# A change to a kernel

A Trainium2 kernel in Tile. Each change is traced through the code before it is run; then its result is given, and at the end why.

## The inputs

From the reference program:

~~~python
D_MODEL = 2048
BATCH = 1
SEQ = 1024
DEPTH = 1
ATT_HEAD_DIM = D_MODEL // 16
ATT_HEADS = 8
ATT_KV_HEADS = 2
ATT_WIDTH = ATT_HEADS * ATT_HEAD_DIM
ATT_KV_WIDTH = ATT_KV_HEADS * ATT_HEAD_DIM
WINDOW = 128
ATT_BLOCK = 128
ROPE_THETA = 10000.0
M_HEADS = 4
M_V_DIM = D_MODEL // 8
M_QK_DIM = M_V_DIM // 2
M_WIDTH = M_HEADS * M_V_DIM
M_QK_WIDTH = M_HEADS * M_QK_DIM
M_CHUNK = 64
MIX_WIDTH = ATT_WIDTH + M_WIDTH
IN_SIZES = (ATT_WIDTH, ATT_KV_WIDTH, ATT_KV_WIDTH, M_QK_WIDTH, M_QK_WIDTH, M_WIDTH, M_WIDTH, 4 * M_HEADS)
IN_WIDTH = ATT_WIDTH + 2 * ATT_KV_WIDTH + 2 * M_QK_WIDTH + 2 * M_WIDTH + 4 * M_HEADS
N_EXPERTS = 16
EXPERT_FF = D_MODEL // 2
CAPACITY_FACTOR = 2
EPS = 1e-6
kernel_name = "hymba_style_swa_mlstm_ec_moe_encoder"
_drawn_inputs = setup_inputs
def setup_inputs(seed: int = 0) -> dict:
    key = jax.random.key(seed)
    ks = jax.random.split(key, 16)
    f32 = jnp.float32
    nrm = lambda k, shape, scale: jax.random.normal(k, shape, f32) * scale
    f_bias = jnp.linspace(3.0, 6.0, M_HEADS, dtype=f32)
    gate_noise = nrm(ks[5], (DEPTH, 4, M_HEADS), 0.1)
    b_gates = gate_noise + jnp.stack([jnp.zeros((M_HEADS,), f32), jnp.zeros((M_HEADS,), f32), f_bias, f_bias])[None]
    return {
        "x": nrm(ks[0], (BATCH, SEQ, D_MODEL), 1.0),
        "c": nrm(ks[1], (BATCH, D_MODEL), 1.0),
        "w_ada": nrm(ks[2], (DEPTH, D_MODEL, 6 * D_MODEL), 0.5 * D_MODEL ** -0.5),
        "b_ada": nrm(ks[3], (DEPTH, 6 * D_MODEL), 0.01),
        "w_in": nrm(ks[4], (DEPTH, D_MODEL, IN_WIDTH), D_MODEL ** -0.5),
        "b_gates": b_gates,
        "q_gain": 1.0 + nrm(ks[6], (DEPTH, ATT_HEAD_DIM), 0.1),
        "k_gain": 1.0 + nrm(ks[7], (DEPTH, ATT_HEAD_DIM), 0.1),
        "sink": nrm(ks[8], (DEPTH, ATT_HEADS), 1.0),
        "m_gain": 1.0 + nrm(ks[9], (DEPTH, M_WIDTH), 0.1),
        "w_out": nrm(ks[10], (DEPTH, MIX_WIDTH, D_MODEL), MIX_WIDTH ** -0.5),
        "w_router": nrm(ks[11], (DEPTH, D_MODEL, N_EXPERTS), D_MODEL ** -0.5),
        "w_gate": nrm(ks[12], (DEPTH, N_EXPERTS, D_MODEL, EXPERT_FF), D_MODEL ** -0.5),
        "w_up": nrm(ks[13], (DEPTH, N_EXPERTS, D_MODEL, EXPERT_FF), D_MODEL ** -0.5),
        "w_down": nrm(ks[14], (DEPTH, N_EXPERTS, EXPERT_FF, D_MODEL), EXPERT_FF ** -0.5),
    }
def setup_inputs(seed=0):
    import zlib
    import numpy as np
    out = dict(_drawn_inputs(seed))
    spreads = {}
    factors = {'b_ada': 5.603, 'q_gain': 8.0, 'k_gain': 8.0, 'sink': 8.0, 'm_gain': 4.556}
    for name, (base, spread) in spreads.items():
        noise = np.random.default_rng([zlib.crc32(name.encode()), seed]).standard_normal(out[name].shape)
        drawn = base * np.exp(spread * noise) if base else spread * noise
        out[name] = __import__('jax').numpy.asarray(drawn.astype(out[name].dtype))
    for name, factor in factors.items():
        out[name] = (out[name] * factor).astype(out[name].dtype)
    return out
~~~

## The kernel

This version passes the check below. Parts that the changes do not touch are left out, as marked.

~~~python
import math
from contextlib import ExitStack
import numpy as np
import concourse.bass as bass
import concourse.tile as tile
from concourse import mybir
from concourse._compat import with_exitstack
F32 = mybir.dt.float32
F32R = mybir.dt.float32r
BF = mybir.dt.bfloat16
I32 = mybir.dt.int32
AF = mybir.ActivationFunctionType
OP = mybir.AluOpType
AX = mybir.AxisListType
PSUM = bass.MemoryType.PSUM
D = 2048
S = 1024
DH = 128
KT = D // 128
NT = S // 128
IN_W = 4624
AQ, AK, AV, MQ, MK, MV, MO, MG = 0, 1024, 1280, 1536, 2048, 2560, 3584, 4608
EPS = 1e-6
QSCALE = DH ** -0.5
BIG = 1e30
def _dram(nc, name, shape, dt=F32):
    return nc.dram_tensor(name, shape, dt, kind="Internal").ap()
def view(ap, offset, dims):
    return bass.AP(tensor=ap.tensor, offset=ap.offset + offset, ap=dims)
class Filler:
    def __init__(self):
        self.queue = []
    def add(self, gen):
        self.queue.append(gen)
    def step(self, n=1):
        while n and self.queue:
            try:
                next(self.queue[0])
                n -= 1
            except StopIteration:
                self.queue.pop(0)
    def drain(self):
        while self.queue:
            self.step()
@with_exitstack
def tile_kernel(ctx: ExitStack, tc: tile.TileContext, x, c, w_ada, b_ada, w_in, b_gates, q_gain, k_gain, sink,
# ... lines 47 to 51 left out
    w_ada, w_in, w_out, w_router = (t.rearrange("l a b -> (l a) b") for t in (w_ada, w_in, w_out, w_router))
    w_gate, w_up, w_down = (t.rearrange("l e a b -> (l e) a b") for t in (w_gate, w_up, w_down))
    qT_d = _dram(nc, "qT_d", (8, 128, S))
    kT_d = _dram(nc, "kT_d", (2, 128, S))
    v_d = _dram(nc, "v_d", (2, 128, NT, DH))
# ... lines 57 to 61 left out
    gate_d = _dram(nc, "gate_d", (16, S))
# ... lines 63 to 70 left out
    consts = ctx.enter_context(tc.tile_pool(name="consts", bufs=1))
    wp_cm = tc.tile_pool(name="wp", bufs=3)
    wp = wp_cm.__enter__()
    psA = ctx.enter_context(tc.tile_pool(name="psA", bufs=4, space=PSUM))
    psB = ctx.enter_context(tc.tile_pool(name="psB", bufs=2, space=PSUM))
    def rsqrt(dst, src, tmp):
        nc.vector.reciprocal(tmp, src)
        nc.scalar.activation(dst, tmp, AF.Sqrt)
        nc.vector.tensor_mul(tmp, dst, dst)
        nc.vector.tensor_mul(tmp, tmp, src)
        nc.vector.tensor_scalar(tmp, tmp, -0.5, 1.5, op0=OP.mult, op1=OP.add)
        nc.vector.tensor_mul(dst, dst, tmp)
    def bank(tag="s", pool=None, dt=F32):
        pool = pool or (psA if tag == "acc" else psB)
        return pool.tile([128, 512], dt, name=tag, tag=tag)
    ident = consts.tile([128, 128], F32, name="ident")
    nc.scalar.dma_start(ident, ident_in)
    ones = consts.tile([128, 128], F32, name="ones")
    nc.vector.memset(ones, 1.0)
    cols = consts.tile([128, 106], F32, name="cols")
    b_col = cols[:, 0:96]
    sc1p = consts.tile([128, 16], F32, name="sc1p")
    sh1 = consts.tile([128, 16], F32, name="sh1")
    csil = consts.tile([128, 16], F32, name="csil")
    qg = consts.tile([128, 1], F32, name="qg")
    kg = consts.tile([128, 1], F32, name="kg")
    mean = consts.tile([128, 128], F32, name="mean")
    nc.vector.memset(mean, 1.0 / DH)
    epsc = consts.tile([128, 1], F32, name="epsc")
    nc.vector.memset(epsc, EPS)
    gb = consts.tile([128, 1], F32, name="gb")
# ... lines 102 to 104 left out
    maskA = consts.tile([128, 384], F32, name="maskA")
    nc.scalar.dma_start(maskA, near)
    sinkb = consts.tile([128, 8], F32, name="sinkb")
    nc.scalar.dma_start(sinkb, view(sink, 0, [[0, 128], [1, 8]]))
    with tc.tile_pool(name="init", bufs=1, side="right") as ip:
        craw = ip.tile([128, 16], F32, name="craw")
        nc.scalar.dma_start(craw, view(c, 0, [[16, 128], [1, 16]]))
        ce = ip.tile([128, 16], F32, name="ce")
        nc.scalar.activation(ce, craw, AF.Exp, scale=-1.0)
# ... lines 114 to 116 left out
        rows = ip.tile([106, 128], F32, name="rows")
# ... lines 118 to 125 left out
        nc.vector.tensor_copy(kg, cols[:, 97:98])
    ada_fill, att_fill = Filler(), Filler()
    hp = tc.tile_pool(name="hp", bufs=1)
    hpool = hp.__enter__()
    hh = [hpool.tile([128, 2, S], F32R, name=f"hh{i}") for i in range(8)]
    hl = [hpool.tile([128, 2, S], F32R, name=f"hl{i}") for i in range(8)]
    def ada_unit(pool, u, rows_at_once, eng):
        acc = pool.tile([128, 512], F32, name="ada_acc", bufs=1)
        for j0 in range(0, 16, rows_at_once):
            t = pool.tile([128, rows_at_once, 512], F32, name="ada_w")
# ... lines 136 to 144 left out
        yield acc
    def ada_col(pool, u, dst, bcol, plus, rows_at_once, eng):
        acc = None
        for acc in ada_unit(pool, u, rows_at_once, eng):
            if acc is None:
                yield
        ps = bank("t")
        for b in range(4):
            nc.tensor.matmul(ps[:, b:b + 1], acc[:, b * 128:(b + 1) * 128], ones[:, 0:1], start=True, stop=True)
        nc.vector.scalar_tensor_tensor(dst, ps[:, 0:4], plus, bcol, op0=OP.add, op1=OP.add)
        yield
    def ada_row(pool, u, rows_at_once, eng):
        acc = None
        bias = pool.tile([1, 512], F32, name="ada_b", bufs=1)
        eng.dma_start(bias, b_ada[:, u * 512:(u + 1) * 512])
        for acc in ada_unit(pool, u, rows_at_once, eng):
            if acc is None:
                yield
        ps = bank("t")
        nc.tensor.matmul(ps[0:1], ones[:, 0:1], acc, start=True, stop=True)
        row = pool.tile([1, 512], F32, name="ada_r", bufs=1)
        nc.vector.tensor_add(row, ps[0:1], bias)
        eng.dma_start(view(mod_d, (u - 8) * 512, [[512, 1], [1, 512]]), row)
        yield
    ap_cm = tc.tile_pool(name="adap", bufs=2)
    ap = ap_cm.__enter__()
    bp_cm = tc.tile_pool(name="bias", bufs=1)
    bp = bp_cm.__enter__()
    with tc.tile_pool(name="xp", bufs=1, side="right") as xp:
        def x_pair(g):
            xt = [xp.tile([128, D], F32, name="xt", tag="xt", bufs=3) for _ in range(2)]
            dg = [xp.tile([128, 128], F32, name="dg", tag="dg", bufs=4) for _ in range(2)]
            for i in range(2):
                r = (2 * g + i) * 128
                nc.sync.dma_start(xt[i], x[r:r + 128, :])
                sq = bank("acc")
                ss = xp.tile([128, 8], F32, name="ss", tag="ss", bufs=4)
                for q in range(4):
                    nc.scalar.activation(sq, xt[i][:, q * 512:(q + 1) * 512], AF.Square, accum_out=ss[:, q:q + 1])
                nc.vector.tensor_reduce(ss[:, 4:5], ss[:, 0:4], axis=AX.X, op=OP.add)
                nc.vector.tensor_scalar(ss[:, 5:6], ss[:, 4:5], 1.0 / D, EPS, op0=OP.mult, op1=OP.add)
                rsqrt(ss[:, 6:7], ss[:, 5:6], ss[:, 7:8])
                nc.vector.tensor_scalar(dg[i], ident, ss[:, 6:7], None, op0=OP.mult)
            for kk in range(8):
                ps = bank("s" if kk % 2 else "t")
                for j in range(2):
                    for i in range(2):
                        k = 2 * kk + j
                        nc.tensor.matmul(ps[:, j * 256 + i * 128:j * 256 + (i + 1) * 128],
                                         xt[i][:, k * 128:(k + 1) * 128], dg[i], start=True, stop=True)
                p3 = ps.rearrange("p (j n) -> p j n", j=2)
                dst = hh[kk][:, :, g * 256:(g + 1) * 256]
                nc.scalar.copy(dst, p3)
                nc.vector.tensor_sub(hl[kk][:, :, g * 256:(g + 1) * 256], p3, dst)
        x_pair(0)
        x_pair(1)
        for u in range(4):
            for _ in ada_col(ap, 4 + u, sc1p[:, 4 * u:4 * u + 4], b_col[:, 16 + 4 * u:20 + 4 * u], 1.0, 2, nc.sync):
                pass
            if u < 2:
                x_pair(2 + u)
    gcol = consts.tile([128, 3, 64], F32, name="gcol")
    alb = consts.tile([128, 64], F32, name="alb")
    def gate_prep(pool):
        F, B = slice(0, 32), slice(32, 64)
        def t64(name, n=128, bufs=1):
            return pool.tile([64, n], F32, name=name, tag=name, bufs=bufs)
        gi, gf = t64("gi"), t64("gf")
        for dst, q in ((gi, 0), (gf, 2)):
# ... lines 214 to 216 left out
        nc.scalar.activation(u, u, AF.Exp, scale=-1.0)
# ... lines 218 to 223 left out
        def scan(cur, op):
            s = 1
            while s < 128:
                nxt = t64("gs", bufs=2)
                nc.vector.tensor_tensor(nxt[F, s:], cur[F, s:], cur[F, :128 - s], op)
                nc.vector.tensor_copy(nxt[F, :s], cur[F, :s])
                nc.vector.tensor_tensor(nxt[B, :128 - s], cur[B, :128 - s], cur[B, s:], op)
                nc.vector.tensor_copy(nxt[B, 128 - s:], cur[B, 128 - s:])
                cur, s = nxt, 2 * s
            return cur
# ... lines 234 to 241 left out
        M = scan(cur, OP.max)
# ... lines 243 to 272 left out
        nc.scalar.activation(e, M, AF.Exp, bias=mcol[:, 0:1], scale=-1.0)
        nc.sync.dma_start(e_d, e)
        nc.vector.tensor_add(b, b, M)
        nc.scalar.activation(b, b, AF.Exp, scale=-1.0)
        es = t64("gi")
        nc.scalar.activation(es, a, AF.Exp, bias=mcol[:, 2:3])
        nc.sync.dma_start(alb, view(al_d, 0, [[0, 128], [1, 64]]))
        yield
        ps = bank("t")
# ... lines 282 to 285 left out
    def split(raw, kt, width, scale):
        n = raw.shape[1]
        hi = wp.tile([128, n, width], F32R, name="w_hi", tag="w_hi")
        lo = wp.tile([128, n, width], F32R, name="w_lo", tag="w_lo")
        if scale is None:
            nc.scalar.copy(hi, raw)
            nc.vector.tensor_sub(lo, raw, hi)
            return hi, lo
        for j in range(n):
            s = scale[:, kt + j:kt + j + 1]
            nc.scalar.mul(hi[:, j], raw[:, j, :width], s)
            nc.vector.scalar_tensor_tensor(lo[:, j], raw[:, j, :width], s, hi[:, j], op0=OP.mult, op1=OP.subtract)
        return hi, lo
    def bias_step(accv, raw, kt):
        for j in range(raw.shape[1]):
            s = sh1[:, kt + j:kt + j + 1]
            if kt + j == 0:
                nc.vector.tensor_scalar(accv, raw[:, j], s, None, op0=OP.mult)
            else:
                nc.vector.scalar_tensor_tensor(accv, raw[:, j], s, accv, op0=OP.mult, op1=OP.add)
    def load_w(pool, col0, width, kt, n, name, bufs=None):
        raw = pool.tile([128, n, width], F32, name=name, tag=name, bufs=bufs)
        nc.sync.dma_start(raw, view(w_in, kt * 128 * IN_W + col0, [[IN_W, 128], [128 * IN_W, n], [1, width]]))
        return raw
    def bias_cols(accv, nsub):
        ps = bank("t")
        for sub in range(nsub):
            nc.tensor.matmul(ps[:, sub:sub + 1], accv[:, sub * 128:(sub + 1) * 128], ones[:, 0:1],
                             start=True, stop=True)
        col = bp.tile([128, 2], F32, name="bcol", tag="bcol", bufs=4)
        nc.vector.tensor_copy(col[:, 0:nsub], ps[:, 0:nsub])
        return col
    def mm3(ps, ah, al, bh, bl, start, stop):
        nc.tensor.matmul(ps, ah, bh, start=start, stop=False)
        nc.tensor.matmul(ps, ah, bl, start=False, stop=False)
        nc.tensor.matmul(ps, al, bh, start=False, stop=stop)
    def accv_tile(width):
        t = bp.tile([128, 512], F32, name="accv", tag="accv", bufs=2)
        return t[:, 0:width]
    def block_T(col0, evac, nsub=2, hold=None, tag="acc"):
        accs = [[bank(tag) for _ in range(2)] for _ in range(nsub)]
        accv = accv_tile(nsub * 128)
        raws, col = [], None
        for kk in range(8):
            kt = 2 * kk
            raw = hold(kt) if hold else load_w(wp, col0, 256, kt, 2, "w_raw", bufs=4)
            raws.append(raw)
            hi, lo = split(raw, kt, nsub * 128, sc1p)
            if not hold:
                bias_step(accv, raw, kt)
                if kk == 7:
                    col = bias_cols(accv, nsub)
            for sub in range(nsub):
                for half in range(2):
                    for j in range(2):
                        cs = slice(sub * 128, (sub + 1) * 128)
                        ts = slice(half * 512, (half + 1) * 512)
                        mm3(accs[sub][half], hi[:, j, cs], lo[:, j, cs], hh[kk][:, j, ts], hl[kk][:, j, ts],
                            kt + j == 0, kt + j == KT - 1)
            ada_fill.step()
            att_fill.step()
        def finish_bias():
            for i in range(8):
                bias_step(accv, raws[i], 2 * i)
            return bias_cols(accv, nsub)
        def finish(col):
            for sub in range(nsub):
                evac(sub, accs[sub], col[:, sub:sub + 1])
        if hold:
            return finish_bias, finish
        finish(col)
    def ev_tile():
        return wp.tile([128, 512], F32, name="ev", tag="ev", bufs=2)
    def block_N(col0, dst):
        accv = accv_tile(512)
        brow = bp.tile([128, 512], F32, name="brow", tag="brow", bufs=1)
        for th in range(2):
            accs = [bank("acc") for _ in range(4)]
            for kt in range(KT):
                raw = load_w(wp, col0, 512, kt, 1, "w_raw", bufs=4)
                hi, lo = split(raw, kt, 512, sc1p)
                if th == 0:
                    bias_step(accv, raw, kt)
                    if kt == KT - 1:
                        ps = bank("t")
                        nc.tensor.matmul(ps, ones, accv, start=True, stop=True)
                        nc.scalar.copy(brow, ps)
                for tt in range(4):
                    ts = slice((th * 4 + tt) * 128, (th * 4 + tt + 1) * 128)
                    mm3(accs[tt], hh[kt // 2][:, kt % 2, ts], hl[kt // 2][:, kt % 2, ts], hi[:, 0], lo[:, 0],
                        kt == 0, kt == KT - 1)
                if kt % 2:
                    ada_fill.step()
                    att_fill.step()
            for tt in range(4):
                o = ev_tile()
                nc.vector.tensor_add(o, accs[tt], brow)
                nc.scalar.dma_start(dst(th * 4 + tt), o)
    def halves(fn):
        def evac(sub, accs, col):
            for half in range(2):
                fn(sub, half, accs[half], col)
        return evac
    with tc.tile_pool(name="early", bufs=1, side="right") as ep:
        graw = ep.tile([128, KT, 16], F32, name="graw")
        nc.scalar.dma_start(graw, view(w_in, MG, [[IN_W, 128], [128 * IN_W, KT], [1, 16]]))
        gpad = ep.tile([128, KT, 128], F32, name="gpad")
# ... lines 393 to 395 left out
        rope = {}
        def head_evac(gain, sin_cos, store):
            def evac(sub, half, ps, col):
                rp = rope["pool"]
                cs, sn = rope["cos"], rope["sin"]
                ts = slice(half * 512, (half + 1) * 512)
                y = rp.tile([128, 512], F32, name="y", tag="y", bufs=2)
                sq = rp.tile([128, 512], F32, name="sq", tag="sq", bufs=1)
                nc.scalar.activation(sq, ps, AF.Square, bias=col)
                nc.scalar.activation(y, ps, AF.Identity, bias=col)
                pss = bank("s")
                nc.tensor.matmul(pss, mean, sq, start=True, stop=True)
                r = rp.tile([128, 512], F32, name="r", tag="r", bufs=1)
                v = rp.tile([128, 512], F32, name="v", tag="v", bufs=1)
                nc.scalar.activation(v, pss, AF.Identity, bias=epsc)
                nc.vector.reciprocal(sq, v)
                nc.scalar.activation(r, sq, AF.Sqrt)
                nc.gpsimd.tensor_mul(sq, r, r)
                nc.gpsimd.tensor_mul(sq, sq, v)
                nc.gpsimd.tensor_scalar(sq, sq, -0.5, 1.5, op0=OP.mult, op1=OP.add)
                nc.vector.tensor_mul(r, r, sq)
                nc.vector.scalar_tensor_tensor(y, y, gain, r, op0=OP.mult, op1=OP.mult)
                sw = rp.tile([128, 512], F32, name="sw", tag="sw", bufs=2)
                nc.sync.dma_start(sw[0:64], y[64:128])
                nc.sync.dma_start(sw[64:128], y[0:64])
                a = rp.tile([128, 512], F32, name="a", tag="a", bufs=2)
                nc.gpsimd.tensor_mul(a, y, cs[:, ts])
                nc.vector.tensor_mul(sw, sw, sn[:, ts])
                nc.vector.tensor_add(a, a, sw)
                store(sub, half, ts, a)
            return halves(evac)
        def k_store(sub, half, ts, a):
            nc.sync.dma_start(kT_d[sub, :, ts], a)
        def gate_evac(sub, half, ps, col):
            g = ev_tile()
            nc.scalar.activation(g, ps, AF.Identity, bias=col)
            for q in range(4):
                nc.sync.dma_start(gate_d[4 * q:4 * q + 4, half * 512:(half + 1) * 512], g[32 * q:32 * q + 4])
        k_bias, k_fin = block_T(AK, head_evac(kg, None, k_store),
                                hold=lambda kt: load_w(ep, AK, 256, kt, 2, f"w_hold{kt}"))
        g_bias, g_fin = block_T(0, halves(gate_evac), nsub=1, hold=lambda kt: gpad[:, kt:kt + 2], tag="s")
        for u in range(4):
            for _ in ada_col(ap, u, sh1[:, 4 * u:4 * u + 4], b_col[:, 4 * u:4 * u + 4], 0.0, 2, nc.sync):
                pass
        k_col, g_col = k_bias(), g_bias()
        nc.vector.tensor_add(g_col[:, 0:1], g_col[:, 0:1], gb)
    for u in range(8, 24):
        ada_fill.add(ada_row(ap, u, 2, nc.sync))
    with tc.tile_pool(name="rope", bufs=1, side="right") as rp:
        cosS = rp.tile([128, S], F32, name="cosS")
        nc.scalar.dma_start(cosS, cosT)
        sinS = rp.tile([128, S], F32, name="sinS")
        nc.scalar.dma_start(sinS, sinT)
        rope.update(pool=rp, cos=cosS, sin=sinS)
        k_fin(k_col)
        g_fin(g_col)
        att_fill.add(gate_prep(rp))
        def v_evac(sub, half, ps, col):
            y = rp.tile([128, 512], F32, name="y", tag="y", bufs=2)
            nc.scalar.activation(y, ps, AF.Identity, bias=col)
            pv = bank("s")
            for b in range(4):
                nc.tensor.transpose(pv[:, b * 128:(b + 1) * 128], y[:, b * 128:(b + 1) * 128], ident)
            o = rp.tile([128, 512], F32, name="a", tag="a", bufs=2)
            nc.vector.tensor_copy(o, pv)
            nc.sync.dma_start(v_d[sub, :, half * 4:half * 4 + 4, :], o)
        block_T(AV, halves(v_evac))
        for b in range(4):
            def q_store(sub, half, ts, a, b=b):
                nc.sync.dma_start(qT_d[2 * b + sub, :, ts], a)
            block_T(AQ + 256 * b, head_evac(qg, None, q_store))
    at_cm = tc.tile_pool(name="att", bufs=2, side="right")
    at = at_cm.__enter__()
    def attention():
        for g in range(2):
            kT = at.tile([128, S], F32, name="kT", tag="kT", bufs=1)
            nc.sync.dma_start(kT, kT_d[g])
            vS = at.tile([128, NT, DH], F32, name="vS", tag="vS", bufs=1)
            nc.sync.dma_start(vS, v_d[g])
            for n in range(NT):
                lo, hi = max(n - 1, 0), min(n + 2, NT)
                nk = (hi - lo) * 128
                m0 = (lo - (n - 1)) * 128
                q = at.tile([128, 4, 128], F32, name="q", tag="q")
                nc.sync.dma_start(q, view(qT_d, 4 * g * 128 * S + n * 128, [[S, 128], [128 * S, 4], [1, 128]]))
                yield
                st = at.tile([128, 5, 4], F32, name="st", tag="st")
                P, dg = [], []
                for h in range(4):
                    ps = bank("s")
                    nc.tensor.matmul(ps[:, 0:nk], q[:, h], kT[:, lo * 128:hi * 128], start=True, stop=True)
                    p = at.tile([128, 384], F32, name="P", tag="P", bufs=4)
                    nc.vector.tensor_tensor_reduce(p[:, 0:nk], ps[:, 0:nk], maskA[:, m0:m0 + nk], 1.0,
                                                   sinkb[:, 4 * g + h:4 * g + h + 1], op0=OP.add, op1=OP.max,
                                                   accum_out=st[:, 0, h:h + 1])
                    P.append(p)
                    if h % 2:
                        hs = slice(h - 1, h + 1)
                        nc.vector.tensor_scalar(st[:, 1, hs], st[:, 0, hs], -1.0, None, op0=OP.mult)
                        nc.vector.tensor_sub(st[:, 2, hs], sinkb[:, 4 * g + h - 1:4 * g + h + 1], st[:, 0, hs])
                        nc.scalar.activation(st[:, 2, hs], st[:, 2, hs], AF.Exp)
                        for e in (h - 1, h):
                            nc.scalar.activation(P[e][:, 0:nk], P[e][:, 0:nk], AF.Exp, bias=st[:, 1, e:e + 1],
                                                 accum_out=st[:, 3, e:e + 1])
                        nc.vector.tensor_add(st[:, 3, hs], st[:, 3, hs], st[:, 2, hs])
                        nc.vector.reciprocal(st[:, 4, hs], st[:, 3, hs])
                        for e in (h - 1, h):
                            d = at.tile([128, 128], F32, name="dg", tag="dg", bufs=4)
                            nc.gpsimd.tensor_scalar(d, ident, st[:, 4, e:e + 1], None, op0=OP.mult)
                            dg.append(d)
                        yield
                PT = []
                for b in range(hi - lo):
                    pp = bank("t")
                    for h in range(4):
                        nc.tensor.matmul(pp[:, h * 128:(h + 1) * 128], P[h][:, b * 128:(b + 1) * 128], dg[h],
                                         start=True, stop=True)
                    t = at.tile([128, 512], F32, name="PT", tag="PT", bufs=3)
                    if b == 1:
                        nc.vector.tensor_copy(t, pp)
                    else:
                        nc.scalar.copy(t, pp)
                    PT.append(t)
                    yield
                po = bank("t")
                for b in range(hi - lo):
                    nc.tensor.matmul(po, vS[:, lo + b], PT[b], start=b == 0, stop=b == hi - lo - 1)
                o = at.tile([128, 4, 128], F32, name="ao", tag="ao", bufs=1)
                nc.scalar.copy(o.rearrange("p h t -> p (h t)"), po)
                nc.sync.dma_start(view(mix_d, 4 * g * 128 * S + n * 128, [[S, 128], [128 * S, 4], [1, 128]]), o)
                yield
    att_fill.add(attention())
    for b in range(2):
        def mk_evac(sub, half, ps, col, b=b):
            o = ev_tile()
            nc.scalar.activation(o, ps, AF.Identity, bias=col)
            nc.scalar.dma_start(mkT_d[2 * b + sub, :, half * 512:(half + 1) * 512], o)
        def mq_evac(sub, half, ps, col, b=b):
            o = ev_tile()
            nc.vector.tensor_scalar(o, ps, col, QSCALE, op0=OP.add, op1=OP.mult)
            nc.scalar.dma_start(mqT_d[2 * b + sub, :, half * 512:(half + 1) * 512], o)
        block_T(MK + 256 * b, halves(mk_evac))
        block_T(MQ + 256 * b, halves(mq_evac))
    for b in range(2):
        block_N(MV + 512 * b, lambda t, b=b: mv_d[t * 128:(t + 1) * 128, b * 512:(b + 1) * 512])
    for b in range(4):
        def mo_evac(sub, half, ps, col, b=b):
            if half == 0:
                nc.vector.tensor_scalar(col, col, -1.0, None, op0=OP.mult)
            o = ev_tile()
            nc.scalar.activation(o, ps, AF.Exp, bias=col, scale=-1.0)
            nc.vector.tensor_scalar(o, o, 1.0, None, op0=OP.add)
            nc.vector.reciprocal(o, o)
            nc.scalar.dma_start(smo_d[2 * b + sub, :, half * 512:(half + 1) * 512], o)
        block_T(MO + 256 * b, halves(mo_evac))
# ... lines 551 to 559 left out
    mx_cm = tc.tile_pool(name="mx", bufs=1)
    mx = mx_cm.__enter__()
    def mix_tile(k):
        raw = mx.tile([128, S], F32, name="mxr", tag="mxr", bufs=2)
        nc.sync.dma_start(raw, mix_d[k])
        h = mx.tile([128, S], F32R, name=f"mxh{k % 8}", tag=f"mxh{k % 8}")
        l = mx.tile([128, S], F32R, name=f"mxl{k % 8}", tag=f"mxl{k % 8}")
        nc.scalar.copy(h, raw)
        nc.vector.tensor_sub(l, raw, h)
        return h, l
    def out_block(tg, nb, mixes, k0):
        accs = [bank("acc") for _ in range(4)]
        for k in range(8):
            raw = wp.tile([128, 1, 512], F32, name="w_raw", tag="w_raw", bufs=4)
# ... lines 574 to 583 left out
    def mlstm(ml):
        msk = ml.tile([128, 2, 128], F32, name="msk", tag="msk", bufs=1)
        nc.sync.dma_start(msk, after)
        for h in range(4):
            qT = ml.tile([128, S], F32, name="mqT", tag="mqT")
            nc.sync.dma_start(qT, mqT_d[h])
            kT = ml.tile([128, S], F32, name="mkT", tag="mkT")
            nc.sync.dma_start(kT, mkT_d[h])
            V = ml.tile([128, NT, 257], F32, name="mV", tag="mV")
            nc.sync.dma_start(V[:, :, 0:256], view(mv_d, h * 256, [[1024, 128], [128 * 1024, NT], [1, 256]]))
            nc.gpsimd.memset(V[:, :, 256:257], 1.0)
            E = ml.tile([128, 2, S], F32, name="mE", tag="mE", bufs=2)
            nc.sync.dma_start(E, view(M_d, h * S, [[0, 128], [4 * S, 2], [1, S]]))
            qe = ml.tile([128, 2, S], F32, name="mqe", tag="mqe", bufs=2)
            nc.sync.dma_start(qe, view(e_d, h * S, [[0, 128], [4 * S, 2], [1, S]]))
            smo = ml.tile([128, 2, S], F32, name="msm", tag="msm")
            nc.sync.dma_start(smo, view(smo_d, 2 * h * 128 * S, [[S, 128], [128 * S, 2], [1, S]]))
            ke = ml.tile([128, 2, S], F32, name="mke", tag="mke")
            C = ml.tile([128, 2, NT, 257], F32, name="mC", tag="mC")
            hs = ml.tile([128, NT, 256], F32, name="mh", tag="mh")
            st = ml.tile([128, 8, NT], F32, name="mst", tag="mst", bufs=2)
# ... lines 605 to 644 left out
            for c in range(NT):
# ... lines 646 to 660 left out
                t1 = ml.tile([128, 256], F32, name="mt1", tag="mt1", bufs=2)
# ... lines 662 to 669 left out
            for c in range(0, NT, 2):
                pT = bank("t")
                for i in range(2):
                    dg = ml.tile([128, 128], F32, name="mdg", tag="mdg", bufs=2)
# ... lines 674 to 686 left out
    with tc.tile_pool(name="ml", bufs=1, side="right") as ml:
# ... lines 688 to 705 left out
    rt = ctx.enter_context(tc.tile_pool(name="route", bufs=1, side="right"))
    ew = ctx.enter_context(tc.tile_pool(name="ew", bufs=4, side="right"))
    o3_cm = tc.tile_pool(name="o3", bufs=2, side="right")
    o3 = o3_cm.__enter__()
    wr = rt.tile([128, KT, 16], F32, name="wr")
    nc.sync.dma_start(wr, view(w_router, 0, [[16, 128], [128 * 16, KT], [1, 16]]))
    rows2 = o3.tile([32, 128], F32, name="rows2", bufs=1)
# ... lines 713 to 715 left out
    mcols = rt.tile([128, 32], F32, name="mcols")
    nc.vector.tensor_copy(mcols, pt[:, 0:32])
    pr = o3.tile([128, KT, 16], F32, name="pr", bufs=1)
    nc.vector.tensor_mul(pr, wr, mcols[:, 0:16, None].to_broadcast([128, KT, 16]))
    prs = o3.tile([128, 16], F32, name="prs", bufs=1)
# ... lines 721 to 723 left out
    lbias = rt.tile([128, 16], F32, name="lbias")
# ... lines 725 to 727 left out
    sh2x = rt.tile([128, 16], F32, name="sh2x")
    sc2x = rt.tile([128, 16], F32, name="sc2x")
# ... lines 730 to 732 left out
    g1b = o3.tile([128, D], F32, name="g1b", bufs=1)
    nc.sync.dma_start(g1b, view(mod_d, 0, [[0, 128], [1, D]]))
    g2b = rt.tile([128, D], F32, name="g2b")
    nc.sync.dma_start(g2b, view(mod_d, 3 * D, [[0, 128], [1, D]]))
    lg = rt.tile([128, NT, 16], F32, name="lg")
    ssq = rt.tile([128, NT, 4], F32, name="ssq")
    rs = rt.tile([128, 4, NT], F32, name="rs")
    aff = rt.tile([128, NT, 16], F32, name="aff")
    mixes = [None] * 8
    for tg in range(2):
        for nb in range(4):
# ... lines 744 to 746 left out
            for k, accs in enumerate(out_block(tg, nb, mixes, 8)):
                if k < 4:
                    r = (tg * 4 + k) * 128
                    pa = o3.tile([128, 512], F32, name="pa", bufs=3)
                    nc.sync.dma_start(pa, pa_d[r:r + 128, ns])
                    xr = o3.tile([128, 512], F32, name="xr", bufs=3)
                    nc.sync.dma_start(xr, x[r:r + 128, ns])
                    pre.append((pa, xr))
            for tt in range(4):
# ... lines 756 to 762 left out
                xq = o3.tile([128, 512], F32, name="xq", bufs=1)
# ... lines 764 to 769 left out
                xT = o3.tile([128, 512], F32, name="xT", bufs=2)
# ... lines 771 to 783 left out
        L = lg[:, g]
# ... lines 785 to 797 left out
    info = rt.tile([128, NT, 16, 8], BF, name="info")
    slot = rt.tile([128, NT, 16], F32, name="slot")
    iot = rt.tile([128, 128], F32, name="iot")
    nc.gpsimd.iota(iot, pattern=[[1, 128]], base=0, channel_multiplier=0, allow_small_or_imprecise_dtypes=True)
    with tc.tile_pool(name="top", bufs=1, side="right") as tp:
        affT = [tp.tile([16, S], F32, name=f"affT{i}") for i in range(2)]
# ... lines 804 to 808 left out
        v8 = tp.tile([16, 128], F32, name="v8")
# ... lines 810 to 816 left out
        thr = tp.tile([128, 16], F32, name="thr")
        nc.vector.tensor_copy(thr, pt[:, 0:16])
        ge = tp.tile([128, NT, 2, 16], F32, name="ge")
# ... lines 820 to 822 left out
        geb = tp.tile([128, NT + 1, 2, 16], BF, name="geb")
        nc.vector.tensor_copy(geb[:, 0:NT], ge)
        gx = tp.tile([128, NT + 1, 2, 16], BF, name="gx")
# ... lines 826 to 828 left out
        tri = tp.tile([128, 128], BF, name="tri")
# ... lines 830 to 832 left out
        onb = tp.tile([128, 128], BF, name="onb")
# ... lines 834 to 838 left out
        rk = tp.tile([128, NT + 1, 2, 16], F32, name="rk")
        nc.vector.tensor_scalar(rk, ppv, -1000.0, None, op0=OP.add)
        cg = tp.tile([128, 16], F32, name="cg")
# ... lines 842 to 845 left out
        nc.vector.tensor_scalar(slot, slot, 999.0, None, op0=OP.add)
        rem = tp.tile([128, NT, 16], F32, name="rem")
        src = tp.tile([128, NT, 16], F32, name="src")
        pcol = tp.tile([128, 1], F32, name="pcol")
# ... lines 850 to 854 left out
        for base, v in ((2, aff), (5, src)):
# ... lines 856 to 860 left out
    mo_p = ctx.enter_context(tc.tile_pool(name="moe", bufs=2))
    def prep(e):
        oh = mo_p.tile([128, NT, 128], BF, name="oh")
# ... lines 864 to 868 left out
        mt = mo_p.tile([128, 12], F32, name="mt")
        nc.vector.tensor_copy(mt[:, 0:8], pm[:, 0:8])
        nc.vector.tensor_scalar(mt[:, 8:9], mt[:, 0:1], 128.0, None, op0=OP.mult)
        idx = mo_p.tile([128, 1], I32, name="idx")
# ... lines 873 to 877 left out
        dg = mo_p.tile([128, 128], F32, name="edg")
        nc.vector.tensor_scalar(dg, ident, mt[:, 10:11], None, op0=OP.mult)
        xg = mo_p.tile([128, D], F32, name="xg")
# ... lines 881 to 883 left out
    def tokens_T(p):
        xh = mo_p.tile([128, KT, 128], F32R, name="xh", bufs=1)
        xl = mo_p.tile([128, KT, 128], F32R, name="xl", bufs=1)
        for q in range(4):
            ps = bank("t")
            tmp = mo_p.tile([128, 512], F32, name="xtmp", bufs=1)
# ... lines 890 to 900 left out
    def chunk(src, offset, ld):
        raw = ew.tile([128, 4, 1024], F32, name="ew", tag="ew")
        nc.sync.dma_start(raw, view(src, offset, [[4 * ld, 128], [ld, 4], [1, 1024]]))
        for j in range(4):
            hi = mo_p.tile([128, 1024], F32R, name="ehi", bufs=3)
            lo = mo_p.tile([128, 1024], F32R, name="elo", bufs=3)
            nc.scalar.copy(hi, raw[:, j])
            nc.vector.tensor_sub(lo, raw[:, j], hi)
            yield j, hi, lo
    def gate_up(e, p):
        accs = []
        for src in (w_gate, w_up):
# ... lines 913 to 920 left out
        hid = mo_p.tile([128, 1024], F32, name="hid", bufs=1)
        for q in range(2):
            sg = mo_p.tile([128, 512], F32, name="sg", bufs=2)
# ... lines 924 to 928 left out
    def down(e, p):
        hh = mo_p.tile([128, 8, 128], F32R, name="hTh", bufs=1)
        hl = mo_p.tile([128, 8, 128], F32R, name="hTl", bufs=1)
# ... lines 932 to 940 left out
        y = mo_p.tile([128, D], F32, name="y", bufs=2)
        for half in range(2):
# ... lines 943 to 955 left out
    E = 16
# ... lines 957 to 965 left out
_INS = ["x", "c", "w_ada", "b_ada", "w_in", "b_gates", "q_gain", "k_gain", "sink", "m_gain", "w_out", "w_router",
# ... lines 967 to 972 left out
    cos, sin = np.cos(ang).astype(f).T, np.sin(ang).astype(f).T
# ... lines 974 to 976 left out
    after = np.stack([np.where(t >= s, 0.0, BIG), np.where(t <= s, 0.0, BIG)], 1).astype(f)
# ... lines 978 to 981 left out
def bind(nc, inputs):
    arrays, args = {}, []
    given = [(n, np.ascontiguousarray(inputs[n])) for n in _INS] + list(_constants().items())
    for name, a in given:
        a = np.ascontiguousarray(a)
        arrays[f"in_{name}_dram"] = a
        args.append(nc.dram_tensor(f"in_{name}_dram", a.shape, mybir.dt.from_np(a.dtype), kind="ExternalInput").ap())
    args.append(nc.dram_tensor("out_0_dram", (1, S, D), F32, kind="ExternalOutput").ap())
    return arrays, args
def kernel(**inputs):
    import concourse.bacc as _bacc
    from concourse.bass_utils import run_bass_kernel_spmd as _run
    nc = _bacc.Bacc("TRN2", target_bir_lowering=False, num_devices=1)
    arrays, args = bind(nc, inputs)
    with tile.TileContext(nc) as tc:
        tile_kernel(tc, *args)
    r = _run(nc, [arrays], core_ids=[0])
    return r.results[0]["out_0_dram"]
~~~

## The check

Each version is built for the chip and then run in the instruction-level simulator with its race detector on. The run must end, and the outputs must be finite and agree with the reference within bounds. A version can fail by a data race, a semaphore race, a deadlock, NaN or inf, wrong values, a read of memory that it has not written, or a refusal by the build. The simulator fills memory that was never written with NaN and refuses most reads of bytes that still belong to an earlier tile. Tile gives a tile its slot at its first write; tiles of one tag take their slots in the order in which the code first writes them, while other ready work may be reordered; a deadlock over slots is found when the kernel is built. The race detector takes semaphore waits and drains, with what follows from them, as order. Queue order serves between TensorE's matmuls and transposes, except in the row-tile case below; on another engine it does not order a compute instruction's write after an earlier compute instruction's read, whatever the distance. It also counts as data races, when nothing orders them, two engines on one PSUM bank and 32-partition quadrant, reads included; two matmuls from different row tiles of one tiling mode into one bank and quadrant; and two Pool instructions in which different Q7 cores both read or both write the same 16 partitions, the cores being counted from each operand's start partition. A wait on an engine's compute instruction covers its earlier compute instructions. Most reads of SBUF or PSUM bytes last written under another tensor's name are refused, padding included.

## Change 1, to the kernel above

~~~diff
--- before.py
+++ after.py
@@ -74,8 +74,8 @@
     psA = ctx.enter_context(tc.tile_pool(name="psA", bufs=4, space=PSUM))
     psB = ctx.enter_context(tc.tile_pool(name="psB", bufs=2, space=PSUM))
     def rsqrt(dst, src, tmp):
-        nc.vector.reciprocal(tmp, src)
-        nc.scalar.activation(dst, tmp, AF.Sqrt)
+        nc.scalar.activation(tmp, src, AF.Ln)
+        nc.scalar.activation(dst, tmp, AF.Exp, scale=-0.5)
         nc.vector.tensor_mul(tmp, dst, dst)
         nc.vector.tensor_mul(tmp, tmp, src)
         nc.vector.tensor_scalar(tmp, tmp, -0.5, 1.5, op0=OP.mult, op1=OP.add)
@@ -89,15 +89,13 @@
     nc.vector.memset(ones, 1.0)
     cols = consts.tile([128, 106], F32, name="cols")
     b_col = cols[:, 0:96]
-    sc1p = consts.tile([128, 16], F32, name="sc1p")
+    sc1p = [consts.tile([128, 4], F32, name=f"sc1p{u}") for u in range(4)]
     sh1 = consts.tile([128, 16], F32, name="sh1")
     csil = consts.tile([128, 16], F32, name="csil")
     qg = consts.tile([128, 1], F32, name="qg")
     kg = consts.tile([128, 1], F32, name="kg")
     mean = consts.tile([128, 128], F32, name="mean")
     nc.vector.memset(mean, 1.0 / DH)
-    epsc = consts.tile([128, 1], F32, name="epsc")
-    nc.vector.memset(epsc, EPS)
     gb = consts.tile([128, 1], F32, name="gb")
     nc.vector.memset(gb, 0.0)
     for g in range(4):
@@ -125,6 +123,7 @@
         nc.vector.tensor_scalar(qg, cols[:, 96:97], QSCALE, None, op0=OP.mult)
         nc.vector.tensor_copy(kg, cols[:, 97:98])
     ada_fill, att_fill = Filler(), Filler()
+    nc.scalar.preload_act_table_set("natural_log_exp_and_others")
     hp = tc.tile_pool(name="hp", bufs=1)
     hpool = hp.__enter__()
     hh = [hpool.tile([128, 2, S], F32R, name=f"hh{i}") for i in range(8)]
@@ -166,10 +165,8 @@
         nc.vector.tensor_add(row, ps[0:1], bias)
         eng.dma_start(view(mod_d, (u - 8) * 512, [[512, 1], [1, 512]]), row)
         yield
-    ap_cm = tc.tile_pool(name="adap", bufs=2)
-    ap = ap_cm.__enter__()
-    bp_cm = tc.tile_pool(name="bias", bufs=1)
-    bp = bp_cm.__enter__()
+    ae_cm = tc.tile_pool(name="adae", bufs=4, side="right")
+    ae = ae_cm.__enter__()
     with tc.tile_pool(name="xp", bufs=1, side="right") as xp:
         def x_pair(g):
             xt = [xp.tile([128, D], F32, name="xt", tag="xt", bufs=3) for _ in range(2)]
@@ -196,13 +193,12 @@
                 dst = hh[kk][:, :, g * 256:(g + 1) * 256]
                 nc.scalar.copy(dst, p3)
                 nc.vector.tensor_sub(hl[kk][:, :, g * 256:(g + 1) * 256], p3, dst)
-        x_pair(0)
-        x_pair(1)
-        for u in range(4):
-            for _ in ada_col(ap, 4 + u, sc1p[:, 4 * u:4 * u + 4], b_col[:, 16 + 4 * u:20 + 4 * u], 1.0, 2, nc.sync):
-                pass
-            if u < 2:
-                x_pair(2 + u)
+        for g in range(4):
+            x_pair(g)
+    ap_cm = tc.tile_pool(name="adap", bufs=2)
+    ap = ap_cm.__enter__()
+    bp_cm = tc.tile_pool(name="bias", bufs=1)
+    bp = bp_cm.__enter__()
     gcol = consts.tile([128, 3, 64], F32, name="gcol")
     alb = consts.tile([128, 64], F32, name="alb")
     def gate_prep(pool):
@@ -292,7 +288,8 @@
             nc.vector.tensor_sub(lo, raw, hi)
             return hi, lo
         for j in range(n):
-            s = scale[:, kt + j:kt + j + 1]
+            k = kt + j
+            s = scale[k // 4][:, k % 4:k % 4 + 1]
             nc.scalar.mul(hi[:, j], raw[:, j, :width], s)
             nc.vector.scalar_tensor_tensor(lo[:, j], raw[:, j, :width], s, hi[:, j], op0=OP.mult, op1=OP.subtract)
         return hi, lo
@@ -322,16 +319,17 @@
     def accv_tile(width):
         t = bp.tile([128, 512], F32, name="accv", tag="accv", bufs=2)
         return t[:, 0:width]
-    def block_T(col0, evac, nsub=2, hold=None, tag="acc"):
-        accs = [[bank(tag) for _ in range(2)] for _ in range(nsub)]
-        accv = accv_tile(nsub * 128)
-        raws, col = [], None
+    def block_T(col0, evac, nsub=2, raws=None, shifted=True, before=None, pace=1):
+        accs = [[bank("acc") for _ in range(2)] for _ in range(nsub)]
+        accv = accv_tile(nsub * 128) if shifted else None
+        col = None
         for kk in range(8):
             kt = 2 * kk
-            raw = hold(kt) if hold else load_w(wp, col0, 256, kt, 2, "w_raw", bufs=4)
-            raws.append(raw)
+            if before:
+                before(kk)
+            raw = raws(kt) if raws else load_w(wp, col0, 256, kt, 2, "w_raw", bufs=4)
             hi, lo = split(raw, kt, nsub * 128, sc1p)
-            if not hold:
+            if shifted:
                 bias_step(accv, raw, kt)
                 if kk == 7:
                     col = bias_cols(accv, nsub)
@@ -342,18 +340,11 @@
                         ts = slice(half * 512, (half + 1) * 512)
                         mm3(accs[sub][half], hi[:, j, cs], lo[:, j, cs], hh[kk][:, j, ts], hl[kk][:, j, ts],
                             kt + j == 0, kt + j == KT - 1)
-            ada_fill.step()
+            ada_fill.step(pace)
             att_fill.step()
-        def finish_bias():
-            for i in range(8):
-                bias_step(accv, raws[i], 2 * i)
-            return bias_cols(accv, nsub)
-        def finish(col):
-            for sub in range(nsub):
-                evac(sub, accs[sub], col[:, sub:sub + 1])
-        if hold:
-            return finish_bias, finish
-        finish(col)
+        for sub in range(nsub):
+            for half in range(2):
+                evac(sub, half, accs[sub][half], col[:, sub:sub + 1] if shifted else None)
     def ev_tile():
         return wp.tile([128, 512], F32, name="ev", tag="ev", bufs=2)
     def block_N(col0, dst):
@@ -381,11 +372,22 @@
                 o = ev_tile()
                 nc.vector.tensor_add(o, accs[tt], brow)
                 nc.scalar.dma_start(dst(th * 4 + tt), o)
-    def halves(fn):
-        def evac(sub, accs, col):
-            for half in range(2):
-                fn(sub, half, accs[half], col)
+    raw_d = _dram(nc, "raw_d", (10, 128, 512))
+    def keep(base):
+        def evac(sub, half, ps, col):
+            o = ev_tile()
+            nc.scalar.copy(o, ps)
+            nc.scalar.dma_start(raw_d[base + 2 * sub + half], o)
         return evac
+    def scale_unit(kk):
+        if kk % 2 == 0:
+            u = kk // 2
+            for _ in ada_col(ae, 4 + u, sc1p[u], b_col[:, 16 + 4 * u:20 + 4 * u], 1.0, 2, nc.sync):
+                pass
+    block_T(AK, keep(0), shifted=False, before=scale_unit)
+    for u in range(4):
+        ada_fill.add(ada_col(ae, u, sh1[:, 4 * u:4 * u + 4], b_col[:, 4 * u:4 * u + 4], 0.0, 2, nc.sync))
+    block_T(AV, keep(4), shifted=False, pace=3)
     with tc.tile_pool(name="early", bufs=1, side="right") as ep:
         graw = ep.tile([128, KT, 16], F32, name="graw")
         nc.scalar.dma_start(graw, view(w_in, MG, [[IN_W, 128], [128 * IN_W, KT], [1, 16]]))
@@ -393,52 +395,80 @@
         nc.gpsimd.memset(gpad, 0.0)
         for g in range(4):
             nc.vector.tensor_copy(gpad[:, :, 32 * g:32 * g + 4], graw[:, :, 4 * g:4 * g + 4])
-        rope = {}
-        def head_evac(gain, sin_cos, store):
-            def evac(sub, half, ps, col):
-                rp = rope["pool"]
-                cs, sn = rope["cos"], rope["sin"]
-                ts = slice(half * 512, (half + 1) * 512)
-                y = rp.tile([128, 512], F32, name="y", tag="y", bufs=2)
-                sq = rp.tile([128, 512], F32, name="sq", tag="sq", bufs=1)
-                nc.scalar.activation(sq, ps, AF.Square, bias=col)
-                nc.scalar.activation(y, ps, AF.Identity, bias=col)
-                pss = bank("s")
-                nc.tensor.matmul(pss, mean, sq, start=True, stop=True)
-                r = rp.tile([128, 512], F32, name="r", tag="r", bufs=1)
-                v = rp.tile([128, 512], F32, name="v", tag="v", bufs=1)
-                nc.scalar.activation(v, pss, AF.Identity, bias=epsc)
-                nc.vector.reciprocal(sq, v)
-                nc.scalar.activation(r, sq, AF.Sqrt)
-                nc.gpsimd.tensor_mul(sq, r, r)
-                nc.gpsimd.tensor_mul(sq, sq, v)
-                nc.gpsimd.tensor_scalar(sq, sq, -0.5, 1.5, op0=OP.mult, op1=OP.add)
-                nc.vector.tensor_mul(r, r, sq)
-                nc.vector.scalar_tensor_tensor(y, y, gain, r, op0=OP.mult, op1=OP.mult)
-                sw = rp.tile([128, 512], F32, name="sw", tag="sw", bufs=2)
-                nc.sync.dma_start(sw[0:64], y[64:128])
-                nc.sync.dma_start(sw[64:128], y[0:64])
-                a = rp.tile([128, 512], F32, name="a", tag="a", bufs=2)
-                nc.gpsimd.tensor_mul(a, y, cs[:, ts])
-                nc.vector.tensor_mul(sw, sw, sn[:, ts])
-                nc.vector.tensor_add(a, a, sw)
-                store(sub, half, ts, a)
-            return halves(evac)
-        def k_store(sub, half, ts, a):
-            nc.sync.dma_start(kT_d[sub, :, ts], a)
-        def gate_evac(sub, half, ps, col):
-            g = ev_tile()
-            nc.scalar.activation(g, ps, AF.Identity, bias=col)
-            for q in range(4):
-                nc.sync.dma_start(gate_d[4 * q:4 * q + 4, half * 512:(half + 1) * 512], g[32 * q:32 * q + 4])
-        k_bias, k_fin = block_T(AK, head_evac(kg, None, k_store),
-                                hold=lambda kt: load_w(ep, AK, 256, kt, 2, f"w_hold{kt}"))
-        g_bias, g_fin = block_T(0, halves(gate_evac), nsub=1, hold=lambda kt: gpad[:, kt:kt + 2], tag="s")
-        for u in range(4):
-            for _ in ada_col(ap, u, sh1[:, 4 * u:4 * u + 4], b_col[:, 4 * u:4 * u + 4], 0.0, 2, nc.sync):
-                pass
-        k_col, g_col = k_bias(), g_bias()
-        nc.vector.tensor_add(g_col[:, 0:1], g_col[:, 0:1], gb)
+        block_T(0, keep(8), nsub=1, raws=lambda kt: gpad[:, kt:kt + 2], shifted=False, pace=2)
+    ada_fill.drain()
+    ae_cm.__exit__(None, None, None)
+    def with_shift(col0, width, base, evac):
+        nsub = max(width // 128, 1)
+        accv = accv_tile(width)
+        for kk in range(8):
+            t = ap.tile([128, 2, 512], F32, name="ada_w")
+            raw = t[:, :, 0:width]
+            nc.sync.dma_start(raw, view(w_in, kk * 256 * IN_W + col0, [[IN_W, 128], [128 * IN_W, 2], [1, width]]))
+            bias_step(accv, raw, 2 * kk)
+            if kk % 2:
+                yield
+        if width < 128:
+            acc16, accv = accv, accv_tile(128)
+            nc.vector.memset(accv, 0.0)
+            for g in range(4):
+                nc.vector.tensor_copy(accv[:, 32 * g:32 * g + 4], acc16[:, 4 * g:4 * g + 4])
+        col = bias_cols(accv, nsub)
+        if width < 128:
+            nc.vector.tensor_add(col[:, 0:1], col[:, 0:1], gb)
+        yield
+        for sub in range(nsub):
+            for half in range(2):
+                t = ev_tile()
+                nc.sync.dma_start(t, raw_d[base + 2 * sub + half])
+                evac(sub, half, t, col[:, sub:sub + 1])
+                yield
+    rope = {}
+    def head_evac(gain, store):
+        def evac(sub, half, ps, col):
+            rp = rope["pool"]
+            cs, sn = rope["cos"], rope["sin"]
+            ts = slice(half * 512, (half + 1) * 512)
+            y = rp.tile([128, 512], F32, name="y", tag="y", bufs=2)
+            sq = rp.tile([128, 512], F32, name="sq", tag="sq", bufs=1)
+            nc.scalar.activation(sq, ps, AF.Square, bias=col)
+            nc.scalar.activation(y, ps, AF.Identity, bias=col)
+            pss = bank("s")
+            nc.tensor.matmul(pss, mean, sq, start=True, stop=True)
+            r = rp.tile([128, 512], F32, name="r", tag="r", bufs=1)
+            v = rp.tile([128, 512], F32, name="v", tag="v", bufs=1)
+            nc.vector.tensor_scalar(v, pss, EPS, None, op0=OP.add)
+            nc.scalar.activation(r, v, AF.Ln)
+            nc.scalar.activation(r, r, AF.Exp, scale=-0.5)
+            nc.gpsimd.tensor_mul(sq, r, r)
+            nc.gpsimd.tensor_mul(sq, sq, v)
+            nc.gpsimd.tensor_scalar(sq, sq, -0.5, 1.5, op0=OP.mult, op1=OP.add)
+            nc.vector.tensor_mul(r, r, sq)
+            nc.vector.scalar_tensor_tensor(y, y, gain, r, op0=OP.mult, op1=OP.mult)
+            sw = rp.tile([128, 512], F32, name="sw", tag="sw", bufs=2)
+            nc.sync.dma_start(sw[0:64], y[64:128])
+            nc.sync.dma_start(sw[64:128], y[0:64])
+            a = rp.tile([128, 512], F32, name="a", tag="a", bufs=2)
+            nc.gpsimd.tensor_mul(a, y, cs[:, ts])
+            nc.vector.tensor_mul(sw, sw, sn[:, ts])
+            nc.gpsimd.tensor_add(a, a, sw)
+            store(sub, half, ts, a)
+        return evac
+    def k_store(sub, half, ts, a):
+        nc.sync.dma_start(kT_d[sub, :, ts], a)
+    def gate_evac(sub, half, ps, col):
+        nc.scalar.activation(ps, ps, AF.Identity, bias=col)
+        for q in range(4):
+            nc.sync.dma_start(gate_d[4 * q:4 * q + 4, half * 512:(half + 1) * 512], ps[32 * q:32 * q + 4])
+    def v_evac(sub, half, ps, col):
+        rp = rope["pool"]
+        nc.scalar.activation(ps, ps, AF.Identity, bias=col)
+        pv = bank("s")
+        for b in range(4):
+            nc.tensor.transpose(pv[:, b * 128:(b + 1) * 128], ps[:, b * 128:(b + 1) * 128], ident)
+        o = rp.tile([128, 512], F32, name="a", tag="a", bufs=2)
+        nc.vector.tensor_copy(o, pv)
+        nc.sync.dma_start(v_d[sub, :, half * 4:half * 4 + 4, :], o)
     for u in range(8, 24):
         ada_fill.add(ada_row(ap, u, 2, nc.sync))
     with tc.tile_pool(name="rope", bufs=1, side="right") as rp:
@@ -447,23 +477,15 @@
         sinS = rp.tile([128, S], F32, name="sinS")
         nc.scalar.dma_start(sinS, sinT)
         rope.update(pool=rp, cos=cosS, sin=sinS)
-        k_fin(k_col)
-        g_fin(g_col)
+        att_fill.add(with_shift(AK, 256, 0, head_evac(kg, k_store)))
+        att_fill.add(with_shift(MG, 16, 8, gate_evac))
         att_fill.add(gate_prep(rp))
-        def v_evac(sub, half, ps, col):
-            y = rp.tile([128, 512], F32, name="y", tag="y", bufs=2)
-            nc.scalar.activation(y, ps, AF.Identity, bias=col)
-            pv = bank("s")
-            for b in range(4):
-                nc.tensor.transpose(pv[:, b * 128:(b + 1) * 128], y[:, b * 128:(b + 1) * 128], ident)
-            o = rp.tile([128, 512], F32, name="a", tag="a", bufs=2)
-            nc.vector.tensor_copy(o, pv)
-            nc.sync.dma_start(v_d[sub, :, half * 4:half * 4 + 4, :], o)
-        block_T(AV, halves(v_evac))
+        att_fill.add(with_shift(AV, 256, 4, v_evac))
         for b in range(4):
             def q_store(sub, half, ts, a, b=b):
                 nc.sync.dma_start(qT_d[2 * b + sub, :, ts], a)
-            block_T(AQ + 256 * b, head_evac(qg, None, q_store))
+            block_T(AQ + 256 * b, head_evac(qg, q_store))
+        att_fill.drain()
     at_cm = tc.tile_pool(name="att", bufs=2, side="right")
     at = at_cm.__enter__()
     def attention():
@@ -534,20 +556,16 @@
             o = ev_tile()
             nc.vector.tensor_scalar(o, ps, col, QSCALE, op0=OP.add, op1=OP.mult)
             nc.scalar.dma_start(mqT_d[2 * b + sub, :, half * 512:(half + 1) * 512], o)
-        block_T(MK + 256 * b, halves(mk_evac))
-        block_T(MQ + 256 * b, halves(mq_evac))
+        block_T(MK + 256 * b, mk_evac)
+        block_T(MQ + 256 * b, mq_evac)
     for b in range(2):
         block_N(MV + 512 * b, lambda t, b=b: mv_d[t * 128:(t + 1) * 128, b * 512:(b + 1) * 512])
     for b in range(4):
         def mo_evac(sub, half, ps, col, b=b):
-            if half == 0:
-                nc.vector.tensor_scalar(col, col, -1.0, None, op0=OP.mult)
             o = ev_tile()
-            nc.scalar.activation(o, ps, AF.Exp, bias=col, scale=-1.0)
-            nc.vector.tensor_scalar(o, o, 1.0, None, op0=OP.add)
-            nc.vector.reciprocal(o, o)
+            nc.scalar.activation(o, ps, AF.Sigmoid, bias=col)
             nc.scalar.dma_start(smo_d[2 * b + sub, :, half * 512:(half + 1) * 512], o)
-        block_T(MO + 256 * b, halves(mo_evac))
+        block_T(MO + 256 * b, mo_evac)
     att_fill.drain()
     ada_fill.drain()
     at_cm.__exit__(None, None, None)
~~~

### Trace

1. Hunks in the diff's order.
- `rsqrt`: reciprocal and Sqrt become Ln and Exp with scale -0.5.
- `sc1p`: four [128, 4] tiles instead of one [128, 16]; `epsc` removed.
- `preload_act_table_set` added on ScalarE.
- Pool `adae` (bufs=4, right) opens before `xp`; `adap` and `bias` open after it; the ada columns leave the x phase.
- `split` indexes `scale[k // 4]`.
- `block_T`: parameters `raws`, `shifted`, `before`, `pace`; accumulators are always "acc"; evac is called per half.
- New `raw_d`, `keep`, `scale_unit`; K, V and gate blocks run unshifted into DRAM.
- New generator `with_shift`: "ada_w", "accv", "t", "bcol" and "ev" tiles.
- `head_evac`, `gate_evac`, `v_evac` move out; rope phase queues three `with_shift` generators around `gate_prep`, then drains.
- `mo_evac` uses Sigmoid.

2. Does `rsqrt` still give the same value? exp(-0.5 ln src) = src^-0.5, and the Newton line corrects it. In place `nc.scalar.activation(r, r, AF.Exp, scale=-0.5)` starts from Ln(v), with v = mean square + EPS, positive. Closed by `tensor_scalar(v, pss, EPS, None, op0=OP.add)`, a single VectorE read of PSUM written to SBUF.

3. Is each `sc1p[u]` written before it is read? In `block_T(AK, ..., before=scale_unit)`, kk=0 runs u=0, then `split` at kt=0 reads k=0,1, so `scale[0]`. kk=1 reads k=2,3, still `scale[0]`. kk=2 writes u=1 and reads k=4,5. kk=6 writes u=3; kk=7 reads k=14,15. `if kk % 2 == 0` closes it: each tile is written just before its first reader.

4. Who writes `sh1` before `bias_step`? Four `ada_col` generators are queued before AV; `ada_fill.drain()` runs before any shifted block. `ae_cm.__exit__` follows the drain and the "early" exit, so the right side closes in stack order.

5. Space. `wp`: w_hi 3 x 2048, w_lo 3 x 2048, w_raw 4 x 2048, ev 2 x 2048 = 24576. `hp`: 16 x 8192 = 131072. `adap`: 2 x 4096 + 3 x 2048 = 14336. `bias`: 3 x 2048 + 4 x 8, 6176 before padding. `adae`: 4 x 4096 + 2048 = 18432. "early": 1024 + 8192 = 9216. The sum is 203808. The visible consts are ident, ones, mean 1536, cols 424, maskA 1536, gcol 768, alb 256, and about 300 of small ones: near 4820. Total about 208630 bytes against about 208 KiB, so it fits by some 4 KiB as far as the printed lines go; ada_unit's left-out lines could add tiles. The x phase swaps the 20.5 KB of `adap` and `bias` for 18.4 KB. The rope phase keeps its tags.

6. Are the stored raw values the right ones? `keep(0)` fills raw_d 0 to 3, `keep(4)` 4 to 7, `keep(8)` 8 and 9. `with_shift(AK, 256, 0)`, `(MG, 16, 8)` and `(AV, 256, 4)` read exactly `base + 2 * sub + half`. The ev tiles are SBUF, so `gate_evac`'s DMA and `v_evac`'s transpose have legal operands; the Trainium skill's PSUM page bars DMA only from PSUM.

7. Does the interleaving of `with_shift` and `block_T` have enough "accv" slots? `accv_tile` has `bufs=2`. Each AQ block holds one from `bias_step` at kk=0 until `bias_cols` at kk=7. A generator holds another. For width 16 the line `acc16, accv = accv, accv_tile(128)` takes one more while `acc16` is still to be read. The overlap depends on the step number.

8. Count the steps of `att_fill`, one per kk. The AK generator: `if kk % 2: yield` gives steps 1 to 4 (kk=1,3,5,7); step 5 does `bias_cols` and yields; steps 6 to 9 are the four evacs. AQ block b=0 uses steps 1 to 8. Block b=1 uses step 9 at its kk=0. Step 10, at kk=1, ends the AK generator and `Filler.step` goes on without counting it, so MG's kk=0,1 run there. Steps 11, 12, 13 fall at block kk=2,3,4. Step 14, at block kk=5, reaches `accv_tile(128)` and `nc.vector.memset(accv, 0.0)`.

9. Who holds slots at step 14? Call block b=1's tile B1, MG's first tile A2, the padded one A3. B0 was freed by b=0's `bias_cols`, AK's tile by step 5. B1 was first written at b=1's kk=0 and A2 at its kk=1. B1 still has `bias_step` at kk=6,7 and `bias_cols` to come. A2 still has the four `tensor_copy(accv[:, 32 * g:...], acc16[...])`, which follow the memset of A3. Both slots are held, so A3 can only wait.

10. Could A2 free first? Its last readers write A3, so they need A3's slot. No. Could B1 free first by reordering? The kk=6 and kk=7 bias steps need only B1, `sh1` and `w_raw`, so they could move ahead. The last reader is the matmul pair in `bias_cols(accv, nsub)`, which writes a new `bank("t")`.

11. Tag "t" decides it. MG's own `bias_cols` at step 14 also takes `bank("t")`, and in code order that comes before block b=1's `bias_cols` at kk=7. Tiles of one tag are first written in code order. MG's "t" bank is first written by a matmul that reads A3. So block b=1's "t" bank waits for MG's, MG's waits for A3, A3 waits for B1's release, and B1's release waits for block b=1's "t" bank. The cycle is closed; a second free PSUM bank would not break it.

12. Does `ada_fill` or the hidden `gate_prep` shift these counts? `ada_fill` is a different queue and takes no "accv". `gate_prep` is queued after MG, so its unseen yields come later than step 14. `att_fill` is empty before the rope phase, as all its additions printed are there or later. The count stands.

13. Remaining places. `mo_evac`'s Sigmoid on `ps + col` equals the old 1/(1+exp(-(ps+col))). `att_fill.drain()` comes before the rope pool closes. `nc.gpsimd.tensor_add(a, a, sw)` has SBUF operands only. The Trainium skill does not say how `preload_act_table_set` behaves.

14. Weighing: the arithmetic, the scale tiles and the DRAM staging hold. The slot cycle of steps 7 to 11 depends on no timing, only on code order, and is met while the kernel is built. The forecast is a deadlock over the "accv" slots, tied shut by the "t" order.

Verdict before the run: it deadlocks (chance of passing: 6 in 100).

### Result

The version deadlocked.

~~~text
DeadlockException: Deadlock detected!
Tile accv_2369 (needed by I-2370, InstMemset from kernel.py::413) is waiting for a slot of tag 'accv' (without tag= or offset=, a tile's tag is its name) of pool 'bias' (bufs=2); all of that tag's slots are held by accv_2077, accv_2184.
Tile ada_b_2736 (needed by I-2737, InstDMACopy from kernel.py::158) is waiting for a slot of tag 'ada_b' (without tag= or offset=, a tile's tag is its name) of pool 'adap' (bufs=1); all of that tag's slots are held by ada_b_2177.
Tile ada_acc_2738 (needed by I-2741, InstTensorScalarPtr from kernel.py::140) is waiting for a slot of tag 'ada_acc' (without tag= or offset=, a tile's tag is its name) of pool 'adap' (bufs=1); all of that tag's slots are held by ada_acc_2179.
Tile ada_w_2885 (needed by I-2886, InstDMACopy from kernel.py::135) is waiting for a slot of tag 'ada_w' (without tag= or offset=, a tile's tag is its name) of pool 'adap' (bufs=2); all of that tag's slots are held by ada_w_2739, ada_w_2825.
Tile ev_3322 (needed by I-3323, InstDMACopy from kernel.py::423) is waiting for a slot of tag 'ev' (without tag= or offset=, a tile's tag is its name) of pool 'wp' (bufs=2); all of that tag's slots are held by ev_2418, ev_2468.
Tile w_raw_2851 (needed by I-2852, InstDMACopy from kernel.py::305) is waiting for a slot of tag 'w_raw' (without tag= or offset=, a tile's tag is its name) of pool 'wp' (bufs=4); all of that tag's slots are held by w_raw_2576, w_raw_2626, w_raw_2702, w_raw_2791.
Tile acc_2571 (needed by I-2586, InstMatmult from kernel.py::316) is waiting for a slot of tag 'acc' (without tag= or offset=, a tile's tag is its name) of pool 'psA' (bufs=4); all of that tag's slots are held by acc_2073, acc_2074, acc_2075, acc_2076.
Tile w_hi_2793 (needed by I-2795, InstActivation from kernel.py::293) is waiting for a slot of tag 'w_hi' (without tag= or offset=, a tile's tag is its name) of pool 'wp' (bufs=3); all of that tag's slots are held by w_hi_2578, w_hi_2628, w_hi_2704.
[cut]
~~~

## Trying a fix

Steps 9 to 11 found it: accv_2369 (I-2370, the InstMemset) is A3, and holders accv_2077 and accv_2184 are B1 and A2. The repair needs padded storage outside "accv"; `ev_tile()` supplies it without enlarging a pool. The message is cut after w_hi_2793.

~~~diff
--- before.py
+++ after.py
@@ -410,5 +410,5 @@
                 yield
         if width < 128:
-            acc16, accv = accv, accv_tile(128)
+            acc16, accv = accv, ev_tile()[:, 0:128]
             nc.vector.memset(accv, 0.0)
             for g in range(4):
~~~

The padded tile no longer waits for B1 or A2, so MG's "t" bank can be written and the cycle opens. In the rope phase "ev" is used only by `with_shift`, with no tile kept across a yield, so two slots suffice. "accv" then carries at most one block tile and one generator tile, and space is unchanged. What remains is a fault the deadlock hid: a race, a value error after Sigmoid or the table preload, or left-out lines. Chance of passing: 77 in 100.

The patched version passed the check.

The pass confirms that a padded tile outside "accv" opens the cycle; the patched version was not run on a chip. The patch cures the fault for the check and keeps the interleaving and the rest of the change. The padded tile now shares the two "ev" slots instead of the two "accv" slots. Storage outside "accv" is one repair; a third "accv" slot would open the cycle too, but its 2048 more bytes per partition do not fit in the rope phase. The claim about "ev" in the rope phase rests on printed lines, and part of `gate_prep` is left out. The printed code shows no second place to mend.

## Why change 1 failed

The deciding rule comes from the check's statement: a tile gets its slot at its first write, and tiles of one tag are first written in code order. Before the change the gate block summed its bias straight from the padded `gpad`, outside the fillers. `k_bias` and `g_bias` held one "accv" tile each, and neither needed another to release it.

On a chip. The build stops while the instructions are being ordered, so no program exists and nothing reaches a chip.

The trace in hindsight. The forecast was right. Steps 8, 9 and 11 decided it, and the message agrees with the two holders and the waiting memset. Step 10's view that the kk=6 and kk=7 bias steps could move ahead fits the `w_raw` holders. Step 11's "t" link is not shown in the printed part of the message, so it stays an inference from the code. Step 5's total of 203808 recounts, but it left `ada_unit` open. The patched version adds no space and passes, which settles the space doubt and, for the check, the `preload_act_table_set` doubt.

To carry over. When a generator is interleaved with a block that holds a tile of the same tag, count the live tiles at the step where the generator takes a second one while still reading its first. Then follow what the other holder's last reader must write, including the code order of that tag.
